# A change to a kernel

A Trainium2 kernel in raw Bass. Each change is traced through the code before it is run; then its result is given, and at the end why.

## The inputs

From the reference program:

~~~python
D_MODEL = 1024
BATCH = 1
SEQ = 1024
DEPTH = 1
DEC_BATCH = 8
DEC_SEQ = 1
PAST_LEN = 8192
PAGE_SIZE = 128
D_MIX = D_MODEL
C_A = D_MIX // 2
C_B = D_MIX - C_A
HEAD_A = 64
H_A = C_A // HEAD_A
LORA_DECAY = 32
LORA_AAA = 32
LORA_GATE = 96
N_SHIFT = 3 * C_A + LORA_DECAY + LORA_AAA + LORA_GATE
N_IN = N_SHIFT + 2 * C_B
SPLIT_A = (C_A, 2 * C_A, 3 * C_A, 3 * C_A + LORA_DECAY, 3 * C_A + LORA_DECAY + LORA_AAA)
CONV_W = 4
LRU_BLOCKS = 8
LRU_BW = C_B // LRU_BLOCKS
LRU_C = 8.0
N_GROUPS = 4
EXP_PER_GROUP = 4
N_EXPERTS = N_GROUPS * EXP_PER_GROUP
TOP_K = 2
D_EXPERT = 256
ALPHA = (2 * DEPTH) ** 0.25
BETA = (8 * DEPTH) ** -0.25
LN_EPS = 1e-5
GN_EPS = 64e-5
kernel_name = "hymba_rwkv7_rglru_hmoe_deepnorm_step"
~~~

The reference program's inputs, by name, type and shape:

~~~text
x_prompt: float32 [1, 1024, 1024]
x_sample: float32 [8, 1, 1024]
c_prompt: float32 [1, 1024]
c_sample: float32 [8, 1024]
state_wkv: float32 [1, 8, 8, 64, 64]
state_shift: float32 [1, 8, 1024]
state_conv: float32 [1, 8, 3, 512]
state_lru: float32 [1, 8, 512]
w_ada: float32 [1, 1024, 6144]
b_ada: float32 [1, 6144]
w_in: float32 [1, 1024, 2720]
mu_shift: float32 [1, 1696]
w0: float32 [1, 512]
w_decay_up: float32 [1, 32, 512]
a0: float32 [1, 512]
w_a_up: float32 [1, 32, 512]
w_g_up: float32 [1, 96, 512]
k_k: float32 [1, 512]
k_a: float32 [1, 512]
r_k: float32 [1, 8, 64]
lnx_gain: float32 [1, 512]
lnx_bias: float32 [1, 512]
conv_w: float32 [1, 4, 512]
conv_b: float32 [1, 512]
w_rgate: float32 [1, 8, 64, 64]
b_rgate: float32 [1, 512]
w_igate: float32 [1, 8, 64, 64]
b_igate: float32 [1, 512]
lru_lambda: float32 [1, 512]
w_out: float32 [1, 1024, 1024]
ln1_gain: float32 [1, 1024]
ln1_bias: float32 [1, 1024]
w_router_group: float32 [1, 1024, 4]
b_router_group: float32 [1, 4]
w_router_expert: float32 [1, 1024, 16]
b_router_expert: float32 [1, 16]
w_exp_gate: float32 [1, 16, 1024, 256]
w_exp_up: float32 [1, 16, 1024, 256]
w_exp_down: float32 [1, 16, 256, 1024]
ln2_gain: float32 [1, 1024]
ln2_bias: float32 [1, 1024]
~~~

## The kernel

This version passes the check below. Parts that the changes do not touch are left out, as marked.

~~~python
from contextlib import ExitStack
import numpy as np
import concourse.bass as bass
from concourse import mybir
ALU = mybir.AluOpType
ACT = mybir.ActivationFunctionType
F32 = mybir.dt.float32
I32 = mybir.dt.int32
U32 = mybir.dt.uint32
AX_X = mybir.AxisListType.X
P = 128
D_MODEL = 1024
KC = D_MODEL // P
SEQ = 1024
DEC = 8
NTOK = SEQ + DEC
NCOL = NTOK + DEC
NJ = 4
HEAD = 64
# ... lines 20 to 26 left out
DECAY = float(np.exp(-0.5))
# ... lines 28 to 44 left out
def build(nc, x_all, c_t, shift_t, wkv0, conv0, lru0, state_conv, w_ada, b_ada, w_in, w_lo, prm, mu_lo,
          w_wa_up, w_g_up, w_rg, w_ig, w_out, ln_rows, w_rt, b_rt, w_gu, w_dn,
          y_all, wkvp_o, wkvs_o, shift_o, conv_o, convs_o, lru_o):
# ... lines 48 to 50 left out
    mod_scr = nc.dram_tensor("mod_scr", (4, 9, D_MODEL), F32, kind="Internal").ap()
    h2_scr = nc.dram_tensor("h2_scr", (NTOK, D_MODEL), F32, kind="Internal").ap()
    slot_scr = nc.dram_tensor("slot_scr", (STEPS * P, D_MODEL), F32, kind="Internal").ap()
    with ExitStack() as ctx:
        def sb(name, shape, stack=ctx):
            return stack.enter_context(nc.sbuf_tensor(name, shape, F32))
        def sem(name):
            return ctx.enter_context(nc.semaphore(name))
        ps = ctx.enter_context(nc.psum_tensor("ps", [P, 8, 512], F32))
        arena = ctx.enter_context(nc.sbuf_tensor("arena", [P, ARENA], F32))
        at = [0]
        def take(n):
            at[0] += n
            assert at[0] <= ARENA
            return arena[:, at[0] - n:at[0]]
        def v3(ap, a):
            return ap.rearrange("p (a b) -> p a b", a=a)
        hT = v3(take(KC * NCOL), KC)
        yT_at = at[0]
        yT = v3(take(KC * NTOK), KC)
        modT = v3(take(16 * 9), 16)
        ident = take(P)
        blk_ones = take(P)
# ... lines 74 to 77 left out
        before = take(P)
# ... lines 79 to 82 left out
        diff_s = take(DEC)
        tok_id = take(9)
        valid = take(9)
        par = v3(take(NPRM * NJ), NPRM)
        der = v3(take(12 * NJ), 12)
# ... lines 88 to 95 stand in the diff
        sd = take(1)
        rs = take(1)
        knorm = take(16)
        gnorm = take(8)
        psm = take(3 * NJ * DEC).rearrange("p (q j b) -> p q j b", q=3, j=NJ)
# ... lines 101 to 113 left out
        consts_ready = sem("consts_ready")
# ... lines 115 to 131 left out
        outs = sem("outs")
        def names(*ns):
            return {n: sem(n) for n in ns}
        h = names("up_mm", "gate_mm", "k_turns", "bonus_mm", "y_turns",
                  "ta_ready", "sq_ready", "nrm_ready", "exp_ready", "gates_tanh",
                  "lru_exp", "lru_mult", "kinv_ready", "conv_ready", "cum_ready", "q_ready",
# ... lines 138 to 144 stand in the diff
        state_out = sem("state_out")
        s_zero = sem("s_zero")
        SAMP = {}
        for who, steps in (("pe", ("s_up", "s_norm", "s_gates", "s_bonmm", "s_turn", "s_yturn", "s_mean", "s_var")),
                           ("act", ("s_wa", "s_nrm", "s_w", "s_lexp", "s_mult", "s_gelu", "s_sqr", "s_gsd")),
# ... lines 150 to 225 left out
        class Grp:
            def __init__(self, g):
# ... lines 228 to 230 left out
                def take(n):
                    nonlocal o
                    o += n
                    return grpb[:, o - n:o]
# ... lines 235 to 238 left out
                self.zt = self.z_flat.rearrange("p (w a t) -> p w a t", w=2, a=2)
                self.vb = take(512)
                self.vtok = self.vb[:, 0:256].rearrange("p (a t) -> p a t", a=2)
                self.btok = self.vb[:, 256:512].rearrange("p (a t) -> p a t", a=2)
# ... lines 243 to 249 stand in the diff
            def bank(self, i):
                return ps[:, self.b + i, :]
        grp = [Grp(0), Grp(1)]
        def pinv(hf, g):
# ... lines 254 to 258 left out
        yT_flat = arena[:, yT_at:yT_at + KC * NTOK]
        ada0 = ([yT_flat[:, NMOD * i:NMOD * (i + 1)] for i in range(4)] +
                [work[:, 5 * D_MODEL + NMOD * i:5 * D_MODEL + NMOD * (i + 1)] for i in range(2)] +
# ... lines 262 to 264 left out
        ada = [yT_flat[:, NTOK * (1 + 4 * i):NTOK * (1 + 4 * i) + NMOD] for i in range(2)]
        brow = v3(yT_flat[:, NTOK + NMOD:NTOK + NMOD + 1024], 2)
        mrow = v3(yT_flat[:, 5 * NTOK + NMOD:5 * NTOK + NMOD + 1024], 2)
        xn = ([work[:, D_MODEL * i:D_MODEL * (i + 1)] for i in range(5)] +
              [grpb[:, GB + D_MODEL * i:GB + D_MODEL * (i + 1)] for i in range(4)])
# ... lines 270 to 272 left out
        x1 = v3(take(9 * D_MODEL), 9)
        rowb = v3(take(4 * D_MODEL), 4)
# ... lines 275 to 290 left out
        lnr = v3(take(4 * D_MODEL), 4)
        rows_at = at[0]
        rows_s = v3(take(4 * D_MODEL), 4)
        late = at[0]
        xr2 = v3(take(2 * D_MODEL), 2)
        n2 = v3(take(2 * D_MODEL), 2)
        h2t = v3(take(KC * P), KC)
        wout = v3(arena[:, 0:KC * D_MODEL], KC)
# ... lines 299 to 307 left out
        s_row = take(5 * HEAD).rearrange("p (q k) -> p q k", q=5)
        s_vr, s_sa, s_yr = (take(32) for _ in range(3))
        s_yrow = take(P)[0:32]
        s_conv = arena[:, KC * D_MODEL:KC * D_MODEL + 3 * SN].rearrange("p (j r b) -> p j r b", j=NJ, r=3)
        s_lru0 = arena[:, KC * D_MODEL + 3 * SN:KC * NCOL].rearrange("p (j b) -> p j b", j=NJ)
# ... lines 313 to 323 left out
        xg = v3(take(2 * D_MODEL), 2)
        xgt = [v3(take(D_MODEL), KC) for _ in range(2)]
# ... lines 326 to 335 left out
        V, A, T, G = nc.vector, nc.scalar, nc.tensor, nc.gpsimd
        HV = {**h, **g_, **samp}
# ... lines 338 to 345 left out
        def _(sp):
# ... lines 347 to 352 left out
            sp.dma_start(hT[:, :, NTOK:NCOL], shift_t).then_inc(ld_prev, 16)
# ... lines 354 to 390 left out
            sp.wait_ge(outs, 16 * 5)
            for k in range(KC):
                sp.dma_start(wout[:, k, :], w_out[k]).then_inc(ld_wout, 16)
            sp.wait_ge(HV["half_done"], 2 * NJ)
            sp.wait_ge(HV["y_out"], 4 * NJ)
# ... lines 396 to 408 left out
            for i, (r0, rt) in enumerate(TILES):
# ... lines 410 to 412 left out
                if i == 6:
                    sp.wait_ge(outs, 16 * 8)
# ... lines 415 to 434 left out
            for i, (r0, rt) in enumerate(TILES):
                sp.wait_ge(y_ready, i + 1)
                sp.dma_start(y_all[r0:r0 + rt, :], fz[i][0:rt]).then_inc(y_stored, 16)
            sp.wait_ge(y_stored, 16 * 9)
        @block.gpsimd
        def _(pool):
            def link(ins):
                chain_p.on(ins)
                pool.wait_ge(chain_p.sem, chain_p.n)
# ... lines 444 to 461 left out
            G.memset(eps[:, 0:1], LN_EPS).then_inc(consts_ready, 1)
            link(G.memset(ident, 1.0))
            G.affine_select(out=ident, in_=ident, compare_op=ALU.is_equal, fill=0.0, base=0, pattern=[[-1, P]],
                            channel_multiplier=1).then_inc(consts_ready, 1)
# ... lines 466 to 487 left out
            G.tensor_scalar(blk_mean, blk_ones, 1.0 / HEAD, None, ALU.mult).then_inc(consts_ready, 1)
            pool.wait_ge(ht_dve, 10)
            pool.wait_ge(ht_act, 10)
            pool.dma_start(shift_o, hT[:, :, SEQ - 1:NTOK]).then_inc(outs, 16)
            pool.dma_start(convs_o, state_conv[:, 1:3, :]).then_inc(outs, 16)
# ... lines 493 to 503 left out
            for j in range(NJ):
# ... lines 505 to 507 left out
                pool.dma_start(conv_o[j], prec[:, PAD + SEQ - 3:PAD + NTOK]).then_inc(outs, 16)
# ... lines 509 to 519 left out
            pool.wait_ge(HV["y_out"], 16)
            pool.dma_start(s_Sf, wkv0).then_inc(HV["s_rows"], 16)
            pool.dma_start(wkvp_o.rearrange("j p v -> p j v"), sfin).then_inc(outs, 16)
# ... lines 523 to 542 left out
            pool.wait_ge(outs, 16 * 7)
            pool.wait_ge(*SAMP["s_y"])
            pool.dma_start(wkvs_o, s_Sf).then_inc(outs, 16)
# ... lines 546 to 551 left out
            pool.wait_ge(outs, 16 * 8)
            pool.dma_start(lru_o, lru_last).then_inc(outs, 16)
# ... lines 554 to 580 left out
            pool.wait_ge(outs, 16 * 9)
        @block.tensor
        def _(pe):
# ... lines 584 to 590 left out
            pe.wait_ge(consts_ready, 2)
# ... lines 592 to 607 left out
            pe.wait_ge(consts_ready, 3)
# ... lines 609 to 642 left out
            for j in range(NJ):
                js = slice(P * j, P * j + P)
# ... lines 645 to 648 left out
                def one_head(t):
                    return t.rearrange("p (h c) -> p h c", c=HEAD)[:, :, 0]
                def norms(c):
# ... lines 652 to 661 left out
                    if c == 1:
                        pe.wait_ge(HV["ta_ready"], 2 * j + 2)
                        pe.wait_ge(HV["sq_ready"], 2 * j + 2)
                        for n in range(8):
                            mm = T.matmul(bank[3][:, 2 * n:2 * n + 2], prep_bufs[n // 4][0][:, P * (n % 4):P * (n % 4) + P],
                                          one_head(blk_ones), start=True, stop=True)
                        mm.then_inc(HV["k_turns"], 1)
                def spread(c):
                    if c == 2:
                        pe.wait_ge(HV["kinv_ready"], j + 1)
                        for n in range(8):
                            for hh in range(2):
                                mm = T.matmul(bank[4 + 2 * (n // 4)][HEAD * hh:HEAD * hh + HEAD, P * (n % 4):P * (n % 4) + P],
                                              knorm[:, 2 * n + hh:2 * n + hh + 1].to_broadcast([P, HEAD]), ident,
                                              start=True, stop=True)
                        mm.then_inc(HV["k_turns"], 1)
                def diagonals(c):
                    if c == 0:
                        pe.wait_ge(HV["bb_ready"], j + 1)
                        for hf in range(2):
                            for n in range(4):
                                t_ = slice(P * n, P * n + P)
                                for hh in range(2):
                                    r = slice(HEAD * hh, HEAD * hh + HEAD)
                                    mm = T.matmul(bank[3 + 2 * hf + hh][:, t_], kept[hf][2][r, t_], kept[hf][0][r, t_],
# ... lines 687 to 689 left out
                def bonuses(c):
                    if c == 0:
                        for hf in range(2):
                            pe.wait_ge(HV["gates_tanh"], 2 * j + hf + 1)
                            pe.wait_ge(HV["rkp_ready"], 2 * j + hf + 1)
                            T.matmul(bank[3 + 2 * hf], blk_ones, kept[hf][7], start=True,
# ... lines 696 to 711 left out
                for hf in range(2):
                    it = 2 * j + hf
                    t0 = PAD + hf * HALF
                    AR0, AR1, bb, k2, Bh, Kh, eP, rkp = kept[hf]
                    AR = ARs[hf]
                    def heads():
# ... lines 718 to 730 stand in the diff
                        return slice(grp[g].c0 + P * a, grp[g].c0 + P * a + P)
                    def grams(m, n, g, src):
                        q = grp[g]
                        for hh, a, r in heads():
                            mm = T.matmul(q.bank(2 * n + hh)[:, 256 * a:256 * a + 256], src[r, toks(g, a)],
# ... lines 736 to 741 left out
                    else:
                        pe.wait_ge(HV["y_roots"], 2 * it)
                        grams(1, 0, 1, bb)
                        pe.wait_ge(HV["half_done"], it)
                    grams(hf, 1, 1, k2)
                    def turn(m, g):
                        q = grp[g]
# ... lines 749 to 751 left out
                        for a in range(2):
                            for b_, o, src in ((2, 0, AR0_[:, toks(g, a)]), (2, 256, Kh_[:, toks(g, a)]),
                                               (3, 0, pv[:, v0 + P * a:v0 + P * a + P]),
                                               (3, 256, Bh_[:, toks(g, a)])):
                                mm = T.transpose(q.bank(b_)[:, o + P * a:o + P * a + P], src, ident)
# ... lines 757 to 761 left out
                    for g in range(2):
                        q = grp[g]
                        stage(g, "akv_mm", ("tok_out",),
                              [(q.bank(3)[:, P * a + HEAD * hh:P * a + HEAD * hh + HEAD], q.ak[:, hh, a, 0, :],
                                q.vtok[:, a, HEAD * hh:HEAD * hh + HEAD]) for hh, a, r in heads()])
                    pe.wait_ge(p_in, 80 * (j + 1))
                    for g in range(2):
                        q = grp[g]
                        stage(g, "u_mm", ("dt_out", "akv_out"),
                              [(zunit(g, 0)[:, :, a, hh], pinv(hf, g)[:, hh, a], q.z[:, :, a, hh]) for hh, a, r in heads()])
                    for g in range(2):
                        q = grp[g]
                        stage(g, "w_mm", ("u_out",),
                              [(zunit(g, 1)[:, :, a, hh], q.dtg[:, hh, a, 0, :], q.u[:, :, a, hh]) for hh, a, r in heads()])
                    for g in range(2):
                        q = grp[g]
                        stage(g, "z_mm", ("w_out",),
                              [(zunit(g, 2)[:, :, a, hh], pinv(hf, g)[:, hh, a], q.z[:, :, a, hh]) for hh, a, r in heads()])
                    for g in range(2):
                        q = grp[g]
# ... lines 782 to 789 stand in the diff
                            T.matmul(q.bank(1)[r, P * a:P * a + P], q.z[:, 1, a, hh, :], q.dtg[:, hh, a, 1, :],
                                     start=(a == 0), stop=False, skip_group_check=True)
                            T.matmul(q.bank(1)[r, P * a:P * a + P], q.vtok[:, a, r], q.ak[:, hh, a, 1, :],
                                     start=False, stop=False, skip_group_check=True)
                    def state_step(g, n):
                        q = grp[g]
                        gi = 2 * it + g
# ... lines 797 to 818 stand in the diff
                    for n in range(1, 4):
                        state_step(0, n)
                    state_step(1, 0)
                    pe.wait_ge(HV["y_out"], 2 * it + 1)
                    if hf == 0:
                        grams(1, 0, 0, kept[1][2])
                    elif j < NJ - 1:
                        keys_chunk(j + 1, 0)
                    state_step(1, 1)
                    state_step(1, 2)
                    if hf == 0:
                        grams(1, 1, 0, kept[1][3])
                    state_step(1, 3)
                    T.matmul(bank[6], g_up[:, js], pgd[:, t0:t0 + HALF], start=True, stop=True)
                    pe.wait_ge(HV["y_out"], 2 * it + 2)
                    T.matmul(bank[4], blk_mean, Y, start=True, stop=True).then_inc(HV["y_turns"], 1)
                    if hf and j < NJ - 1:
                        keys_chunk(j + 1, 1)
                    pe.wait_ge(HV["y_roots"], 2 * it + 1)
                    for n in range(4):
                        mm = T.matmul(bank[5][:, 2 * n:2 * n + 2], tmp[:, P * n:P * n + P], one_head(blk_mean),
                                      start=True, stop=True)
                    mm.then_inc(HV["y_turns"], 1)
# ... lines 842 to 845 left out
                    pe.wait_ge(HV["y_sums"], 2 * it + 2)
                    for n in range(4):
                        for hh in range(2):
                            mm = T.matmul(bank[7][HEAD * hh:HEAD * hh + HEAD, P * n:P * n + P],
                                          gnorm[:, 2 * n + hh:2 * n + hh + 1].to_broadcast([P, HEAD]), ident,
# ... lines 851 to 853 left out
            for b_, lhs, rhs in ((4, wa_up[0:32], pwa[0:32]), (5, wa_up[32:64], pwa[32:64]), (6, g_up, pgd)):
                for j in range(NJ):
                    mm = T.matmul(bank[b_][:, DEC * j:DEC * j + DEC], lhs[:, P * j:P * j + P],
                                  rhs[:, PAD + SEQ:PAD + NTOK], start=True, stop=True)
            mm.then_inc(SAMP["s_up"][0], 1)
            pe.wait_ge(*SAMP["s_sq"])
            T.matmul(bank[3][:, 0:SN], blk_ones, s_t.rearrange("p j b -> p (j b)"), start=True,
# ... lines 861 to 874 left out
            def turn_h2(i):
# ... lines 876 to 882 left out
                for k in range(KC):
                    mm = T.transpose(ps[:, 4 + k // 4, P * (k % 4):P * (k % 4) + rt],
                                     n2[0:rt, i % 2, P * k:P * k + P], ident[0:rt, 0:rt])
# ... lines 886 to 896 left out
            T.matmul(bank[5][:, 0:SN], blk_ones, s_t1.rearrange("p j b -> p (j b)"), start=True,
# ... lines 898 to 900 left out
            for q in range(6):
                mm = T.transpose(bank[6 + q // 4][0:SN, P * (q % 4):P * (q % 4) + P], s_vflat[:, SN * q:SN * q + SN], ident)
            mm.then_inc(SAMP["s_turn"][0], 1)
            out_half(0, 1)
            for i in range(1, 9):
                if i == 4:
                    pe.wait_ge(HV["s_yrow"], 16)
                    T.transpose(bank[7][:, 0:SN], s_yrow, ident[0:SN, 0:SN]).then_inc(SAMP["s_yturn"][0], 1)
# ... lines 909 to 929 left out
            for i in range(9):
                mm = T.matmul(bank[1][:, NEXP * (i + 1):NEXP * 10].rearrange("p (i e) -> p i e", e=NEXP), ones,
                              asg[:, i:i + 1, :].to_broadcast([P, 9 - i, NEXP]), start=(i == 0), stop=(i == 8),
                              skip_group_check=True)
# ... lines 934 to 1001 left out
        def _(act):
            def link(ins):
                chain_a.on(ins)
                act.wait_ge(chain_a.sem, chain_a.n)
# ... lines 1006 to 1016 left out
            act.wait_ge(consts_ready, 1)
# ... lines 1018 to 1035 left out
            for k in HT_ACT:
                last = A.activation(hT[:, k, 0:SEQ], hT[:, k, 0:SEQ], ACT.Identity, bias=modT[:, k, 0:1],
                                    scale=modT[:, 8 + k, 0:1])
            last.then_inc(ht_act, 1)
# ... lines 1040 to 1061 left out
            A.activation(pwa[0:32, PAD:PAD + NTOK], pwa[0:32, PAD:PAD + NTOK], ACT.Tanh).then_inc(lora_tanh, 1)
            A.activation(pgd[:, PAD:PAD + NTOK], pgd[:, PAD:PAD + NTOK], ACT.Tanh, scale=0.5).then_inc(lora_tanh, 1)
            act.wait_ge(params_ready, 1)
            for j in range(NJ):
# ... lines 1066 to 1095 left out
                if j:
                    act.wait_ge(outs, 16 * (2 + j))
# ... lines 1098 to 1113 left out
                for hf in range(2):
                    it = 2 * j + hf
                    eP = kept[hf][6]
                    def out(g, name, wait, dst, src):
                        act.wait_ge(HV[wait], 2 * it + g + 1)
                        A.activation(dst, src, ACT.Copy).then_inc(HV[name], 1)
                    for g in range(2):
                        q = grp[g]
                        act.wait_ge(HV["turned"], 2 * it + g + 1)
# ... lines 1123 to 1125 left out
                    for g in range(2):
                        q = grp[g]
                        out(g, "akv_out", "akv_mm", q.z_flat[:, 256:512], q.bank(3)[:, 0:256])
                    for g in range(2):
                        out(g, "u_out", "u_mm", grp[g].u_flat, grp[g].bank(0))
                    for g in range(2):
# ... lines 1132 to 1138 stand in the diff
                    act.wait_ge(HV["y_sums"], 2 * it + 1)
                    A.activation(tmp, Y, ACT.Square).then_inc(HV["y_roots"], 1)
                    if hf and j < NJ - 1:
                        chunk_out(7 + 5 * j, 1, pk)
                    act.wait_ge(HV["y_turns"], 3 * it + 2)
# ... lines 1144 to 1146 left out
            def tile_act(dst, src, f, scale, bias):
                for j in range(NJ):
                    s_ = dcol(scale, j) if isinstance(scale, int) else scale
                    last = A.activation(dst[:, j, :], src(j), f, scale=s_, bias=dcol(bias, j))
                return last
# ... lines 1152 to 1169 left out
            def h2t_copy(i):
# ... lines 1171 to 1174 left out
                for n in range(2):
                    last = A.activation(h2t[:, 4 * n:4 * n + 4, 0:rt],
                                        ps[:, 4 + n, :].rearrange("p (k t) -> p k t", k=4)[:, :, 0:rt], ACT.Copy)
                last.then_inc(h2t_out, 1)
# ... lines 1179 to 1233 left out
            for i, (r0, rt) in enumerate(TILES):
                for a in range(2):
                    last = A.activation(wdiag[i][:, P * a:P * a + P], ident, ACT.Identity, scale=rt_s[5 + a][:, i:i + 1])
                last.then_inc(y_first, 1)
# ... lines 1238 to 1244 left out
        def _(dve):
            def link(ins):
                chain_v.on(ins)
                dve.wait_ge(chain_v.sem, chain_v.n)
# ... lines 1249 to 1256 left out
            TT, TS, STT = V.tensor_tensor, V.tensor_scalar, V.scalar_tensor_tensor
            V.memset(csg, 0.0).then_inc(silu_ready, 1)
            dve.wait_ge(par_tanh, 1)
            link(STT(out=csg[:, :, 0:9], in0=csg[:, :, 0:9], scalar=1.0, in1=cs, op0=ALU.add, op1=ALU.mult))
            done(TS(csg[:, :, 0:9], csg[:, :, 0:9], 0.5, None, ALU.mult), silu_ready, 2)
            dve.wait_ge(ld_const, 16 * 9)
            dve.wait_ge(consts_ready, 1)
            link(TS(brow0[64:128], brow0[64:128], 1.0, None, ALU.add))
# ... lines 1265 to 1270 stand in the diff
            link(TS(der[:, D_ML, :], der[:, D_ML, :], 4.0, None, ALU.mult))
            done(TS(der[:, D_NML, :], der[:, D_ML, :], -1.0, None, ALU.mult), params_ready, 1)
            def moments(src, rt, s_, n):
                V.bn_stats(st[0:rt, 0, :], src[:, 0:512])
# ... lines 1275 to 1300 left out
            hs_ = hT[:, :, SEQ:NTOK]
            link(TT(hs_, hs_, modT[:, 8:16, 1:9], ALU.mult))
            TT(hs_, hs_, modT[:, 0:8, 1:9], ALU.add).then_inc(ht_dve, 1)
            def shift(b_, o, n, mu, rows=P):
                link(TT(tmp[0:rows, 0:n], b_[:, o - 1:o - 1 + n], b_[:, o:o + n], ALU.subtract))
                return STT(out=b_[:, o:o + n], in0=tmp[0:rows, 0:n], scalar=mu, in1=b_[:, o:o + n],
                           op0=ALU.mult, op1=ALU.add)
            S0, S1 = PAD + SEQ, PAD + NTOK
            dve.wait_ge(win_out, 6)
            for b_, mu, rows in ((pwa, mu_wa, 64), (pgd, mu_gd, 96)):
# ... lines 1311 to 1313 left out
                link(STT(out=b_[:, S0:S1], in0=tmp[0:rows, 0:DEC], scalar=mu, in1=b_[:, S0:S1], op0=ALU.mult,
# ... lines 1315 to 1318 left out
            for j in range(NJ):
                def shift_tile(q, b_, mu):
# ... lines 1321 to 1324 left out
                    for o, n, before_, d_ in parts:
                        dst = psm[:, q, j, :] if n == DEC else b_[:, o:o + n]
                        last = STT(out=dst, in0=d_, scalar=pcol(mu, j), in1=b_[:, o:o + n], op0=ALU.mult, op1=ALU.add)
                        if n == DEC:
                            return last
                        lag(last)
                def chunks(ap):
                    return ap.rearrange("p (c t) -> p c t", t=CHUNK)
                def ends(eP):
                    return chunks(eP)[:, :, CHUNK - 1:CHUNK].to_broadcast([P, HALF // CHUNK, CHUNK])
                dve.wait_ge(win_out, 6 + 15 * j + 3)
                done(shift_tile(0, pk, MU_K), HV["shifted"], j + 1)
                V.memset(S[:, 0, :], 0.0).then_inc(s_zero, 1)
                halves = [(2 * j + n + 1, slice(PAD + n * HALF, PAD + (n + 1) * HALF), *prep_bufs[n], *kept[n])
                          for n in range(2)]
                for n1, cols, sq, lam, cum, eN, aa, kk, AR0, AR1, bb, k2, Bh, Kh, eP, rkp in halves:
                    dve.wait_ge(HV["ta_ready"], n1)
                    lag(TS(lam, lam, -0.5 * DECAY, -0.5 * DECAY, ALU.mult, ALU.add))
                for n1, cols, sq, lam, cum, eN, aa, kk, AR0, AR1, bb, k2, Bh, Kh, eP, rkp in halves:
                    lag(V.tensor_tensor_scan(cum, reset, lam, 0.0, ALU.mult, ALU.add))
                for n1, cols, sq, lam, cum, eN, aa, kk, AR0, AR1, bb, k2, Bh, Kh, eP, rkp in halves:
                    lag(TS(aa, aa, 0.5, 0.5, ALU.mult, ALU.add))
                for n1, cols, sq, lam, cum, eN, aa, kk, AR0, AR1, bb, k2, Bh, Kh, eP, rkp in halves:
# ... lines 1348 to 1392 left out
                for n in range(2):
                    o = PAD + n * HALF
                    xc = lru_bufs[n][0]
                    STT(out=xc, in0=prec[:, o:o + HALF], scalar=pcol(CW3, j), in1=xc, op0=ALU.mult,
# ... lines 1397 to 1399 left out
                for k in range(1, 31):
                    w = 31 - k
                    prod = lane_tmp[:, 0:k * w].rearrange("l (s t) -> l s t", t=w)
                    link(TT(prod, m[:, 0:k, k:k + 1].to_broadcast([64, k, w]),
                            m[:, k:k + 1, k + 1:32].to_broadcast([64, k, w]), ALU.mult))
                    last = TT(m[:, 0:k, k + 1:32], m[:, 0:k, k + 1:32], prod, ALU.add)
                    if k < 30:
                        link(last)
                last.then_inc(HV["solved"], 1)
# ... lines 1409 to 1417 left out
                for xc, tr, ti, t2, hs in lru_bufs:
                    STT(out=t2, in0=hs, scalar=1.0, in1=t2, op0=ALU.add, op1=ALU.mult).then_inc(HV["q_ready"], 1)
# ... lines 1420 to 1432 left out
                for n, (xc, tr, ti, t2, hs) in enumerate(lru_bufs):
                    y_ = yT[:, NJ + j, HALF * n:HALF * n + HALF]
                    last = TT(y_, hs, y_, ALU.mult)
                done(last, HV["prep_done"], j + 1)
                for hf in range(2):
                    it = 2 * j + hf
                    n1 = it + 1
                    AR0, AR1, bb, k2, Bh, Kh, eP, rkp = kept[hf]
                    def banks2(g, b_, w):
                        return ps[:, 4 * g + b_:4 * g + b_ + 2, 0:w]
                    def strict_b(gi):
                        q = grp[gi % 2]
                        dve.wait_ge(HV["gram_b"], gi + 1)
                        TT(q.dtg.rearrange("p h a w t -> p (h a) (w t)"),
                           banks2(gi % 2, 0, 512).rearrange("p b (a x) -> p (b a) x", a=2),
                           mask_dt.rearrange("p w t -> p (w t)").unsqueeze(1).to_broadcast([P, 4, 256]),
                           ALU.mult).then_inc(HV["dt_out"], 1)
                    def strict_k(gi):
                        q = grp[gi % 2]
                        dve.wait_ge(HV["gram_k"], gi + 1)
                        TT(q.ak.rearrange("p h a w t -> p (h a) (w t)"),
                           banks2(gi % 2, 2, 512).rearrange("p b (a x) -> p (b a) x", a=2),
                           mask_ak.rearrange("p w t -> p (w t)").unsqueeze(1).to_broadcast([P, 4, 256]),
                           ALU.mult).then_inc(HV["ak_out"], 1)
                    if hf == 0:
                        strict_b(2 * it)
                        strict_b(2 * it + 1)
                        strict_k(2 * it)
                    else:
                        strict_b(2 * it + 1)
                    strict_k(2 * it + 1)
                    for g in range(2):
                        dve.wait_ge(HV["w_mm"], 2 * it + g + 1)
                        TT(grp[g].z_flat, grp[g].z_flat, grp[g].bank(1), ALU.add).then_inc(HV["w_out"], 1)
                    def transitions(g):
                        q = grp[g]
# ... lines 1469 to 1485 stand in the diff
                    for n in range(1, 4):
                        next_state(0, n)
                    next_state(1, 0)
                    if hf == 0:
                        strict_b(2 * it + 2)
                    next_state(1, 1)
                    next_state(1, 2)
                    if hf == 0:
                        strict_k(2 * it + 2)
                    next_state(1, 3)
                    dve.wait_ge(HV["y_turns"], 3 * it + 1)
                    TT(Y, Y, ps[:, 4, :], ALU.subtract).then_inc(HV["y_sums"], 1)
                    if hf:
                        dve.wait_ge(state_out, 8 * (it + 1))
                        lag(V.tensor_copy(sfin[:, j, :], S[:, 0, :]))
                    dve.wait_ge(HV["y_roots"], 2 * it + 2)
                    V.reciprocal(gnorm, gnorm).then_inc(HV["y_sums"], 1)
                    parts = [slice(GRP * g, GRP * g + GRP) for g in range(2)]
                    dve.wait_ge(HV["y_turns"], 3 * it + 3)
# ... lines 1505 to 1512 left out
            def pb(q):
                return par[:, q, :].unsqueeze(2).to_broadcast([P, NJ, DEC])
# ... lines 1515 to 1531 left out
            link(TT(s_t, s_t, der[:, D_OKA, :].unsqueeze(2).to_broadcast([P, NJ, DEC]), ALU.add))
# ... lines 1533 to 1545 left out
            done(STT(out=s_t2, in0=s_t2, scalar=2.0, in1=s_gl, op0=ALU.mult, op1=ALU.mult), *SAMP["s_q"])
# ... lines 1547 to 1552 left out
            link(TT(yT[:, NJ:2 * NJ, SEQ:NTOK], s_hs, s_mu, ALU.mult))
# ... lines 1554 to 1557 left out
            def krow(n):
                return s_row[:, n, :].unsqueeze(1).to_broadcast([P, 32, HEAD])
            def vrow(x_):
                return x_.unsqueeze(2).to_broadcast([P, 32, HEAD])
# ... lines 1562 to 1586 left out
            dve.wait_ge(outs, 16 * 7)
# ... lines 1588 to 1735 left out
            for i, (r0, rt) in enumerate(TILES):
                gb = (rowb if i < 8 else rows_s)[0:rt, 3, :]
                z_ = fz[i][0:rt]
                parts = (slice(0, 512), slice(512, 1024))
# ... lines 1740 to 1742 left out
                for c_ in parts:
                    lag(STT(out=z_[:, c_], in0=x1[0:rt, i, c_], scalar=ALPHA, in1=z_[:, c_], op0=ALU.mult, op1=ALU.add))
# ... lines 1745 to 1750 left out
                chain_v.on(STT(out=z_, in0=z_, scalar=mv[0:rt, 0:1], in1=lnr[0:rt, 2, :], op0=ALU.subtract, op1=ALU.mult))
            scales(8)
def kernel(x_prompt, x_sample, c_prompt, c_sample, state_wkv, state_shift, state_conv, state_lru,
           w_ada, b_ada, w_in, mu_shift, w0, w_decay_up, a0, w_a_up, w_g_up, k_k, k_a, r_k,
           lnx_gain, lnx_bias, conv_w, conv_b, w_rgate, b_rgate, w_igate, b_igate, lru_lambda,
           w_out, ln1_gain, ln1_bias, w_router_group, b_router_group, w_router_expert,
# ... lines 1757 to 1759 left out
    def tiles(v):
        return np.asarray(v).reshape(-1, P).T
    def rows(w):
        w = np.asarray(w)
        return w.reshape(KC, P, -1).transpose(1, 0, 2)
    x = np.concatenate([np.asarray(x_prompt)[0], np.asarray(x_sample)[:, 0]], 0)
    c = np.concatenate([np.asarray(c_prompt), np.asarray(c_sample)], 0)
    wi = np.asarray(w_in)[0]
# ... lines 1768 to 1770 left out
    mu = np.asarray(mu_shift)[0]
    st = np.asarray(state_wkv)[0].reshape(DEC, NJ, 2, HEAD, HEAD)
    d = {
        "x_all": x,
        "c_t": c.reshape(9, KC, P).transpose(2, 1, 0),
        "shift_t": np.asarray(state_shift)[0].reshape(DEC, KC, P).transpose(2, 1, 0),
        "wkv0": st.transpose(1, 0, 2, 3, 4).reshape(P, 2048),
        "conv0": np.asarray(state_conv)[0].reshape(DEC, 3, NJ, P).transpose(3, 2, 1, 0),
        "lru0": np.asarray(state_lru)[0].reshape(DEC, NJ, P).transpose(2, 1, 0),
        "state_conv": np.asarray(state_conv)[0],
        "w_ada": np.asarray(w_ada)[0],
        "b_ada": np.asarray(b_ada)[0].reshape(3, 4, 512).transpose(1, 0, 2).reshape(4, 1536),
        "w_in": np.stack([rows(wi[:, at[q] + P * j:at[q] + P * j + P]).reshape(P, KC * P)
                          for j in range(NJ) for q in ("k", "r", "rec", "v", "gate")]),
        "w_lo": rows(wi[:, 3 * ca:sh]).reshape(P, KC * 160),
        "prm": np.stack([tiles(v) for v in (
            mu[0:ca], mu[ca:2 * ca], mu[2 * ca:3 * ca], w0[0], a0[0], k_k[0], k_a[0], np.asarray(r_k)[0].reshape(-1),
            lnx_gain[0], lnx_bias[0], conv_w[0][0], conv_w[0][1], conv_w[0][2], conv_w[0][3], conv_b[0],
            b_rgate[0], b_igate[0], lru_lambda[0])], 1),
        "mu_lo": mu[3 * ca:].reshape(160, 1),
        "w_wa_up": np.concatenate([np.asarray(w_decay_up)[0], np.asarray(w_a_up)[0]], 0),
        "w_g_up": np.asarray(w_g_up)[0],
        "w_rg": np.asarray(w_rgate)[0].reshape(NJ, P, HEAD),
        "w_ig": np.asarray(w_igate)[0].reshape(NJ, P, HEAD),
        "w_out": np.asarray(w_out)[0].reshape(KC, P, D_MODEL),
        "ln_rows": np.stack([np.asarray(v)[0] for v in (ln1_gain, ln1_bias, ln2_gain, ln2_bias)]),
        "w_rt": rows(np.concatenate([np.asarray(w_router_group)[0], np.asarray(w_router_expert)[0]], 1)),
        "b_rt": np.concatenate([np.asarray(b_router_group)[0], np.asarray(b_router_expert)[0]]).reshape(1, 20),
        "w_gu": np.stack([np.asarray(w_exp_gate)[0], np.asarray(w_exp_up)[0]], 1)
# ... lines 1800 to 1806 stand in the diff
    for name, a in d.items():
        a = np.ascontiguousarray(a)
        arrays[f"in_{name}"] = a
        args[name] = nc.dram_tensor(f"in_{name}", a.shape, mybir.dt.from_np(a.dtype), kind="ExternalInput").ap()
    for name, shape in outs.items():
        args[name] = nc.dram_tensor(f"out_{name}", shape, F32, kind="ExternalOutput").ap()
    build(nc, **args)
# ... lines 1814 to 1821 stand in the diff
    conv_s = np.concatenate([o["convs_o"], cv[3:, None, :]], 1)
    lr = o["lru_o"].transpose(2, 1, 0).reshape(9, 512)
    cc = np.ascontiguousarray
    return (cc(y[None, :SEQ]), cc(y[SEQ:, None]), cc(wkv_p), cc(shf[None, 0:1]), cc(cv[None, None, 0:3]),
            cc(lr[None, 0:1]), cc(wkv_s), cc(shf[None, 1:]), cc(conv_s[None]), cc(lr[None, 1:]))
~~~

## The check

Each version is built for the chip and then run in the instruction-level simulator with its race detector on. The run must end, and the outputs must be finite and agree with the reference within bounds. A version can fail by a data race, a semaphore race, a deadlock, NaN or inf, wrong values, a read of memory that it has not written, or a refusal by the build. The simulator fills memory that was never written with NaN and refuses most reads of bytes that still belong to an earlier tile. The race detector takes semaphore waits and drains, with what follows from them, as order. Queue order serves between TensorE's matmuls and transposes, except in the row-tile case below; on another engine it does not order a compute instruction's write after an earlier compute instruction's read, whatever the distance. It also counts as data races, when nothing orders them, two engines on one PSUM bank and 32-partition quadrant, reads included; two matmuls from different row tiles of one tiling mode into one bank and quadrant; and two Pool instructions in which different Q7 cores both read or both write the same 16 partitions, the cores being counted from each operand's start partition. A wait on an engine's compute instruction covers its earlier compute instructions. Most reads of SBUF or PSUM bytes last written under another tensor's name are refused, padding included.

## Change 1, to the kernel above

~~~diff
--- before.py
+++ after.py
@@ -88,8 +88,10 @@
         mu_wa = take(1)[0:64]
         mu_gd = take(1)[0:96]
         eps = take(2)
-        S = v3(take(2 * P), 2)
-        sfin = v3(take(NJ * P), NJ)
+        S = v3(take(2 * HEAD), 2)
+        sfin = v3(take(NJ * HEAD), NJ)
+        ident_h = take(HEAD)
+        into = v3(take(2 * 4 * HEAD), 2)
         lru_last = v3(take(NJ * 9), NJ)
         st = v3(take(12), 2)
         mv = take(2)
@@ -138,7 +140,7 @@
                   "rkp_ready", "prep_done", "shifted", "bonus_out", "y_sums", "y_roots", "half_done")
         g_ = names("gram_b", "gram_k", "gram_d", "turned", "akv_mm", "u_mm", "w_mm", "z_mm", "rt_mm",
                    "bb_ready", "dt_out", "ak_out", "d_out", "tok_out", "akv_out", "solved",
-                   "u_out", "w_out", "z_out", "rh_out", "tt_out", "y_out")
+                   "u_out", "w_out", "z_out", "rh_out", "tt_out", "y_out", "y_mm")
         lane_in = sem("lane_in")
         p_in = sem("p_in")
         state_mm = sem("state_mm")
@@ -243,7 +245,7 @@
                 self.kflat = take(256)
                 self.ktok = self.kflat.rearrange("p (a t) -> p a t", a=2)
                 o = (7168, 3328)[g]
-                self.tt = take(512).rearrange("p (c a t) -> p c a t", c=2, a=2)
+                self.tt = v3(take(4 * HEAD), 4)
                 self.rh = take(256)
                 self.u_flat = take(512)
                 self.u = self.u_flat.rearrange("p (w a h t) -> p w a h t", w=2, a=2, h=2)
@@ -718,13 +720,14 @@
                         for hh in range(2):
                             for a in range(2):
                                 yield hh, a, slice(HEAD * hh, HEAD * hh + HEAD)
-                    def stage(g, name, waits, products):
+                    def stage(g, name, waits, products, last=True):
                         gi = 2 * it + g
                         for w in waits:
                             pe.wait_ge(HV[w], gi + 1)
                         for out, lhs, rhs in products:
                             mm = T.matmul(out, lhs, rhs, start=True, stop=True)
-                        mm.then_inc(HV[name], 1)
+                        if last:
+                            mm.then_inc(HV[name], 1)
                     def zunit(g, b):
                         return grp[g].bank(b).rearrange("p (w a h t) -> p w a h t", w=2, a=2, h=2)
                     def toks(g, a):
@@ -782,8 +785,15 @@
                         stage(g, "rt_mm", ("z_out",),
                               [(q.bank(0)[r, P * a:P * a + P], q.z[:, 0, a, hh, :], q.dtg[:, hh, a, 1, :])
                                for hh, a, r in heads()] +
-                              [(q.bank(2 + c)[:, P * a:P * a + P], q.zt[HEAD * c:HEAD * c + HEAD, 0, a, :],
-                                q.btok[HEAD * c:HEAD * c + HEAD, a, :]) for a in range(2) for c in range(2)])
+                              [(q.bank(2 + c)[r, HEAD * a:HEAD * a + HEAD], q.zt[HEAD * c:HEAD * c + HEAD, 0, a, r],
+                                q.btok[HEAD * c:HEAD * c + HEAD, a, r]) for c in range(2) for hh, a, r in heads()], False)
+                        for c in range(2):
+                            t_ = slice(HEAD * c, HEAD * c + HEAD)
+                            for hh, a, r in heads():
+                                out = q.bank(2 + c)[r, 128 + HEAD * a:128 + HEAD * a + HEAD]
+                                T.matmul(out, q.btok[t_, a, r], q.zt[t_, 1, a, r], start=True, stop=False)
+                                mm = T.matmul(out, q.ktok[t_, a, r], q.vtok[t_, a, r], start=False, stop=True)
+                        mm.then_inc(HV["rt_mm"], 1)
                     def y_products(g):
                         q = grp[g]
                         for hh, a, r in heads():
@@ -797,22 +807,22 @@
                         if n == 0:
                             pe.wait_ge(HV["tt_out"], gi + 1)
                             pe.wait_ge(HV["rh_out"], gi + 1)
-                        a, c = n // 2, n % 2
-                        r = slice(HEAD * c, HEAD * c + HEAD)
-                        out = q.bank(2 + c)[:, 256:384]
                         cur = 4 * gi + n
-                        if cur >= 2:
-                            pe.wait_ge(state_out, cur - 1)
-                        T.matmul(out, q.btok[r, a, :], q.zt[r, 1, a, :], start=True, stop=False)
-                        T.matmul(out, q.ktok[r, a, :], q.vtok[r, a, :], start=False, stop=False)
                         if cur % 16 == 0:
                             pe.wait_ge(s_zero, j + 1)
                         if cur:
                             pe.wait_ge(state_out, cur)
-                        t_ = slice(P * a + HEAD * c, P * a + HEAD * c + HEAD)
-                        T.matmul(q.bank(1)[:, t_], S[:, n % 2, :], q.rh[:, t_], start=False,
-                                 stop=(n == 3), skip_group_check=True)
-                        T.matmul(out, q.tt[:, c, a, :], S[:, n % 2, :], start=False, stop=True).then_inc(state_mm, 1)
+                        out = q.bank(0)[:, 256 + HEAD * (n % 2):256 + HEAD * (n % 2) + HEAD]
+                        for hh in range(2):
+                            r = slice(HEAD * hh, HEAD * hh + HEAD)
+                            mm = T.matmul(out[r], q.tt[r, n, :], S[r, n % 2, :], start=True, stop=True)
+                        mm.then_inc(state_mm, 1)
+                        for hh in range(2):
+                            r = slice(HEAD * hh, HEAD * hh + HEAD)
+                            mm = T.matmul(q.bank(1)[r, HEAD * n:HEAD * n + HEAD], S[r, n % 2, :], q.rh[r, HEAD * n:HEAD * n + HEAD],
+                                     start=False, stop=(n == 3), skip_group_check=True)
+                        if n == 3:
+                            mm.then_inc(HV["y_mm"], 1)
                     y_products(0)
                     state_step(0, 0)
                     y_products(1)
@@ -1132,7 +1142,7 @@
                         out(g, "z_out", "z_mm", grp[g].z_flat, grp[g].bank(2))
                     for g in range(2):
                         q = grp[g]
-                        act.wait_ge(state_mm, 4 * (2 * it + g + 1))
+                        act.wait_ge(HV["y_mm"], 2 * it + g + 1)
                         A.activation(Y[:, q.c0:q.c0 + GRP], q.bank(1)[:, 0:GRP], ACT.Copy).then_inc(HV["y_out"], 1)
                         if g == 0 and hf and j < NJ - 1:
                             chunk_out(7 + 5 * j, 0, pk)
@@ -1265,6 +1275,8 @@
             for d_, q_, m_ in ((D_W0, W0, 0.5), (D_A0, A0, 0.5), (D_RG, B_RG, 0.5), (D_IG, B_IG, 0.5)):
                 link(TS(der[:, d_, :], par[:, q_, :], m_, None, ALU.mult))
             link(TS(der[:, D_OKA, :], par[:, K_A, :], -1.0, 1.0, ALU.mult, ALU.add))
+            dve.wait_ge(consts_ready, 2)
+            link(TT(ident_h, ident[:, 0:HEAD], ident[:, HEAD:P], ALU.add))
             dve.wait_ge(par_tanh, 2)
             link(TS(der[:, D_ML, :], par[:, LAM, :], -1.0, 0.0, ALU.mult, ALU.max))
             link(TT(der[:, D_ML, :], der[:, D_ML, :], der[:, D_TMP, :], ALU.add))
@@ -1469,17 +1481,17 @@
                         gi = 2 * it + g + 1
                         dve.wait_ge(HV["rt_mm"], gi)
                         TT(q.rh, AR1[:, q.c0:q.c0 + GRP], q.bank(0)[:, 0:GRP], ALU.add).then_inc(HV["rh_out"], 1)
-                        link(TT(q.tt, banks2(g, 2, 256).rearrange("p c (a t) -> p c a t", a=2),
-                                blk_ones.unsqueeze(1).unsqueeze(1).to_broadcast([P, 2, 2, P]), ALU.mult))
                         for n in range(4):
-                            t_ = q.tt[:, n % 2, n // 2, :]
                             end = q.c0 + CHUNK * n + CHUNK - 1
-                            last = STT(out=t_, in0=ident, scalar=eP[:, end:end + 1], in1=t_, op0=ALU.mult, op1=ALU.add)
+                            last = STT(out=q.tt[:, n, :], in0=ident_h, scalar=eP[:, end:end + 1],
+                                       in1=q.bank(2 + n % 2)[:, HEAD * (n // 2):HEAD * (n // 2) + HEAD], op0=ALU.mult, op1=ALU.add)
+                        link(V.tensor_copy(into[:, g, :].rearrange("p (a c v) -> p c a v", a=2, c=2),
+                                           banks2(g, 2, 256)[:, :, 128:256].rearrange("p c (a v) -> p c a v", a=2)))
                         last.then_inc(HV["tt_out"], 1)
                     def next_state(g, n):
                         dve.wait_ge(state_mm, 4 * (2 * it + g) + n + 1)
-                        TT(S[:, (n + 1) % 2, :], grp[g].bank(2 + n % 2)[:, 256:384], blk_ones,
-                           ALU.mult).then_inc(state_out, 1)
+                        TT(S[:, (n + 1) % 2, :], grp[g].bank(0)[:, 256 + HEAD * (n % 2):256 + HEAD * (n % 2) + HEAD],
+                           into[:, g, HEAD * n:HEAD * n + HEAD], ALU.add).then_inc(state_out, 1)
                     transitions(0)
                     next_state(0, 0)
                     transitions(1)
@@ -1800,7 +1812,7 @@
                   .reshape(NEXP, 2, KC, P, DEXP).transpose(0, 3, 2, 1, 4).reshape(NEXP, P, 4096),
         "w_dn": np.asarray(w_exp_down)[0].reshape(NEXP, 2, P, D_MODEL).transpose(0, 2, 1, 3).reshape(NEXP, P, 2048),
     }
-    outs = {"y_all": (NTOK, D_MODEL), "wkvp_o": (NJ, P, P), "wkvs_o": (P, 2048), "shift_o": (P, KC, 9),
+    outs = {"y_all": (NTOK, D_MODEL), "wkvp_o": (NJ, P, HEAD), "wkvs_o": (P, 2048), "shift_o": (P, KC, 9),
             "conv_o": (NJ, P, 11), "convs_o": (DEC, 2, 512), "lru_o": (P, NJ, 9)}
     nc = _bacc.Bacc("TRN2", target_bir_lowering=False, num_devices=1)
     arrays, args = {}, {}
@@ -1814,8 +1826,7 @@
     r = _run(nc, [arrays], core_ids=[0]).results[0]
     o = {name: r[f"out_{name}"] for name in outs}
     y = o["y_all"]
-    sb_ = o["wkvp_o"].reshape(NJ, 2, HEAD, 2, HEAD)
-    wkv_p = np.stack([sb_[:, q, :, q, :] for q in range(2)], 1).transpose(0, 1, 3, 2).reshape(1, 1, 8, HEAD, HEAD)
+    wkv_p = o["wkvp_o"].reshape(NJ, 2, HEAD, HEAD).transpose(0, 1, 3, 2).reshape(1, 1, 8, HEAD, HEAD)
     wkv_s = o["wkvs_o"].reshape(NJ, DEC, 2, HEAD, HEAD).transpose(1, 0, 2, 3, 4).reshape(1, DEC, 8, HEAD, HEAD)
     shf = o["shift_o"].transpose(2, 1, 0).reshape(9, D_MODEL)
     cv = o["conv_o"].transpose(2, 0, 1).reshape(11, 512)
~~~

### Trace

1. Hunks in order.
 - Buffers: `S` becomes [P,2,64] and `sfin` [P,4,64]; `ident_h` (64 columns) and `into` [P,2,256] are new.
 - Semaphore `y_mm` is added.
 - `q.tt` shrinks to [P,4,64].
 - `stage` gains `last=True`, which guards its increment.
 - `rt_mm`: the transition products become 64x64 blocks in banks 2+c, columns 0:128. The btok/zt and ktok/vtok products move here, into columns 128:256.
 - `state_step`: the state product moves to `q.bank(0)` columns 256:384. The wait `state_out >= cur-1` goes, `state_mm` is raised before the y products, and `y_mm` after them at n=3.
 - ACT: the Y copy waits on `y_mm` instead of `state_mm`.
 - DVE setup: `ident_h` is built after `consts_ready >= 2`.
 - DVE loop: `tt` is built from banks 2 and 3, `into` is copied out, and `next_state` reads `bank(0)` plus `into`.
 - Host: `wkvp_o` becomes (4,128,64), with a matching unpack.

2. Space. `S` and `sfin` save 128+256 columns; `ident_h` and `into` add 64+512. Growth is 192 columns, or 768 bytes per partition, and the total cannot be formed. `tt` takes 256 of its former 512 columns.

3. First writers. Does anything read `ident_h` before it is written? Its sources are the two halves of `ident`, whose affine_select carries the second `consts_ready` increment. The DVE waits for 2, and `link` waits for the TT. Row p then has a one in column p mod 64, as a two-head diagonal needs. `S[:,0,:]` is memset, and PE waits `s_zero >= j+1`. `into[:,g,:]` is written in `transitions(g)` before `next_state(g,0)`.

4. Row tiles in `rt_mm`. Contraction rows 64c..64c+63 write only bank 2+c, so bank 2 sees only the lower row tile and bank 3 only the upper. Each start=True/start=False pair is adjacent on one 64x64 output; a later start clears bits and no data. The last matmul carries `rt_mm`, and `stage` with False adds no second increment. This closes.

5. Row tiles in `state_step`. Head hh uses rows r for both operands and writes partitions r. Row tile 0 reaches quadrants 0 and 1, row tile 64 reaches quadrants 2 and 3. Bank 0 and bank 1 are both clean on this count. The y products add with start=False to columns that `y_products` wrote.

6. Index check. `tt[:,n]` reads bank 2+n%2, columns 64*(n//2), matching a=n//2, c=n%2. `into` has view p c a v of (a c v), so slot n=2a+c sits at 64n, and `next_state` reads 64n. For n=3 that is bank 3, columns 192:256 into 192:256. The operands are one PSUM input plus SBUF inputs, which the DVE may take.

7. `last.then_inc(tt_out)` follows the linked copy, yet names the fourth STT. Can the copy's read of banks 2 and 3 then meet a PE write? State products no longer use those banks. In a first half the next group 0 write to those banks is `grams(1,1,0,...)`, after `state_step(1,2)` and its `state_out` wait. The group 1 write to `bank[6]` comes after `state_step(1,3)`. Those `state_out` increments follow the copy's link, so this closes.

8. `S` alternation with the early `state_mm`. At n=0 PE raises `state_mm`, then still reads `S[:,0]` for y. DVE writes `S[:,1]`. `S[:,0]` is written only after `state_mm` of n=1, which stands behind the n=0 y matmuls. The Trainium skill's tensor page says matmuls complete in program order. At n=3 `S[:,1]` is being read while `S[:,0]` is written. Closed.

9. Y copy. With it=0, g=0, `y_mm` reaches 1 after the n=3 y matmuls and the ACT waits for 1; g=1 waits for 2. All of bank 1's partial products are covered.

10. Bank 0 of group 0. The DVE's `next_state(0,3)` now reads physical bank 0, columns 320:384. Who writes it next? For it=0, `grams(1, 0, 0, kept[1][2])` comes after `state_step(1,0)`, where cur=4 and `pe.wait_ge(state_out, 4)` covers `next_state(0,3)`. Closed. Inside the group, each step waits `state_out >= cur` before writing bank 0, so steps n and n-1 do not meet. The rh read is covered by `rh_out` before n=0.

11. Bank 0 of group 1 is physical bank 4, since `banks2` uses 4*g+b_. `state_step(1,3)` at it=0 has cur=7: it waits `state_out >= 7`, writes bank 4 columns 320:384 and raises `state_mm` to 8. `next_state(1,3)` waits `state_mm >= 8`, reads bank 4 and raises `state_out` to 8. What does PE do after that step?
 - `T.matmul(bank[6], g_up[:, js], ...)`, another bank.
 - `pe.wait_ge(HV["y_out"], 2 * it + 2)`, that is 2.
 - `T.matmul(bank[4], blk_mean, Y, start=True, stop=True)`, over the bank that the DVE reads as `ps[:, 4, :]`.

12. Does `y_out >= 2` imply `state_out >= 8`? `y_out` comes from the ACT copy, whose wait is `y_mm >= 2`. That increment is on PE's own y matmul, after `state_mm` was raised. Neither the ACT copy nor PE waits on `state_out` = 8 here, and every line between is printed. Before the change `next_state(1,3)` read bank 7, so the bank 4 matmul had no such reader. The move to `bank(0)` created the pair.

13. Could another DVE signal close it? `y_sums` and `y_roots` waits on PE come after the mean matmul, and DVE's `y_turns` wait stands after `next_state(1,3)`, ordering only the later subtraction. The pair stays open: a DVE read of bank 4, columns 320:384, all four quadrants, against a TensorE write of the whole bank. The Trainium skill's PSUM page calls for guarding by bank and quadrant. The pair recurs for all eight values of it.

14. `into` reuse: the next `transitions(0)` copy and the earlier reads on DVE are separated by linked or waited instructions; `transitions(0)`'s link also covers the read of `into[:,1]`. The `sfin` copy keeps its wait `state_out >= 8*(it+1)`, and the host unpack matches (head, k, v) transposed.

15. Weighing. No cycle of waits and no unwritten read was found, and the arithmetic agrees. The unordered pair in bank 4 is present on every schedule for the detector, even if the DVE usually reads in time. The forecast is a data race between `next_state(1,3)` and the `blk_mean` matmul at the first half.

Verdict before the run: it fails with a data race (chance of passing: 4 in 100).

### Result

The version failed with a data race.

~~~text
PsumBankConflict: PSUM bank conflict (core 0): PE WRITE(ps) and the earlier DVE READ(ps) both use PSUM bank 4, partitions 0-31, and nothing orders them: the earlier instruction is DVE instruction #257 and engine PE is only synchronized with DVE instructions through #255.
Prior Instruction I-5688 : DVE TensorTensor wait:S[state_mm]>=8 out=[dt.float32@arena_set+18219:[[53000, 128], [1, 64]]] in=[dt.float32@ps_set+2368:[[4096, 128], [1, 64]], dt.float32@arena_set+19115:[[53000, 128], [1, 64]]] op=AluOpType.add  update:S[state_out]++1
Current Instruction I-1497 :  PE Matmult wait:S[y_out]>=2 out=[dt.float32@ps_set+2048:[[4096, 128], [1, 512]]] in=[dt.float32@arena_set+31817:[[53000, 128], [1, 512]], dt.float32@arena_set+16976:[[53000, 128], [1, 128]]] start_tensor_calc=True stop_tensor_calc=True tile_size=(128, 128) tile_position=(0, 0)  update:S[y_turns]++1
~~~

## Trying a fix

Steps 11 to 13 found it: DVE #257, waiting for `state_mm` 8, reads bank 4 from ps offset 2368, columns 320:384, in `next_state(1,3)`. The `blk_mean` matmul waits only for `y_out` 2. It must also wait for `state_out` 8*(it+1).

~~~diff
--- before.py
+++ after.py
@@ -842,4 +842,5 @@
                     T.matmul(bank[6], g_up[:, js], pgd[:, t0:t0 + HALF], start=True, stop=True)
                     pe.wait_ge(HV["y_out"], 2 * it + 2)
+                    pe.wait_ge(state_out, 8 * (it + 1))
                     T.matmul(bank[4], blk_mean, Y, start=True, stop=True).then_inc(HV["y_turns"], 1)
                     if hf and j < NJ - 1:
~~~

Each half adds eight `state_out` increments, so the new count includes `next_state(1,3)` for every `it`. Its producer needs `state_mm` and, in a first half, the `grams` results, all issued earlier on PE, so no cycle forms. Group 0's bank is already covered by the wait in `state_step(1,0)`. What remains is a later fault that the first one hid, perhaps in the sample phase or in left-out users of the moved buffers. Chance of passing: 87 in 100.

The patched version passed the check.

The run confirms that the patched version passes in the simulator; it was not run on a chip. The patch cures the fault: the added wait counts the completion of the bank 4 read, and at every `it` the mean matmul stands behind it. It gives up the overlap of `next_state(1, 3)` with that matmul, which was the fault, and with the TensorE work queued behind that matmul. It keeps every part of the change.

## Why change 1 failed

The rule is in the Trainium skill's PSUM page: two engines on one bank and quadrant need order, whichever columns each uses. Before the change, the last DVE step of group 1 read physical bank 7, so the mean matmul did not share a bank with it and `y_out` was enough. By that page an actual overlap on a chip raises `PSUM_COLLISION` and mostly corrupts the read. Whether the two overlap there was not tried.

The trace in hindsight. Steps 10 to 12 decided it, and they hold: step 10 cleared bank 0 of group 0, step 11 found the bank 4 pair, and step 12 showed that `y_out` carries no `state_out` of 8.

Step 8 is brief at one point. It closes n=3 by naming different slots and leaves out the next write of `S[:,1]`. That write waits for a later `state_mm`, behind those y matmuls in program order, so the conclusion stands.

Step 14 says "linked or waited instructions" without quoting each one. The patched version keeps those lines and passes, which settles that doubt for the simulator only.

To carry over. When a change moves a PSUM result to another bank, list every access to the new physical bank in the same quadrants, earlier and later, reads and whole-bank matmuls included. For each pair on two different engines, check that something orders it. For a later writer, its waits must carry the completion of the moved read, not just of the product that fed it.
